# A change to a kernel

A Trainium2 kernel in Tile. Each change is traced through the code before it is run; then its result is given, and at the end why.

## The inputs

From the reference program:

~~~python
D_MODEL = 1024
BATCH = 1
SEQ = 256
DEPTH = 1
DEC_BATCH = 1
DEC_SEQ = 256
PAST_LEN = 128
HEAD_DIM = 64
N_HEADS_A = 8
N_KV_A = 2
WIN_A = 128
DILATED_GROUPS = ((128, 1), (512, 4), (2048, 16))
HB_PER_GROUP = 4
N_HEADS_B = HB_PER_GROUP * len(DILATED_GROUPS)
N_HEADS_M = 4
HEAD_DIM_M = 128
N_MEM = 256
D_FF = 4 * D_MODEL
NUM_BUCKETS = 32
MAX_DIST = 1024
N_BIAS_HEADS = N_HEADS_A + N_HEADS_B
EPS = 1e-6
NEG = -1e30
W_A = N_HEADS_A * HEAD_DIM
W_KV_A = N_KV_A * HEAD_DIM
W_B = N_HEADS_B * HEAD_DIM
W_B_OUT = HB_PER_GROUP * HEAD_DIM
W_M = N_HEADS_M * HEAD_DIM_M
IN_SPLITS = (W_A, W_KV_A, W_KV_A, W_B, W_B, W_B, W_M, D_MODEL, D_MODEL, D_MODEL)
N_IN = sum(IN_SPLITS)
kernel_name = "hybrid_gated_local_dilated_memory_encoder"
_drawn_inputs = setup_inputs
def setup_inputs(seed: int = 0) -> dict:
    key = jax.random.key(seed)
    ks = jax.random.split(key, 20)
    f32 = jnp.float32
    def dense(k, shape):
        return jax.random.normal(k, shape, f32) * (shape[-2] ** -0.5)
    def gain(k, shape):
        return 1.0 + 0.1 * jax.random.normal(k, shape, f32)
    return {
        "x_prompt": jax.random.normal(ks[0], (BATCH, SEQ, D_MODEL), f32),
        "x_sample": jax.random.normal(ks[1], (DEC_BATCH, DEC_SEQ, D_MODEL), f32),
        "mem_prompt": jax.random.normal(ks[2], (BATCH, N_MEM, D_MODEL), f32),
        "mem_sample": jax.random.normal(ks[3], (DEC_BATCH, N_MEM, D_MODEL), f32),
        "rel_bias": 0.5 * jax.random.normal(ks[4], (NUM_BUCKETS, N_BIAS_HEADS), f32),
        "norm1_g": gain(ks[5], (DEPTH, D_MODEL)),
        "w_in": dense(ks[6], (DEPTH, D_MODEL, N_IN)),
        "mem_norm_g": gain(ks[7], (DEPTH, D_MODEL)),
        "w_mem_kv": dense(ks[8], (DEPTH, D_MODEL, 2 * W_M)),
        "sink_logit": 0.5 * jax.random.normal(ks[9], (DEPTH, N_HEADS_A), f32),
        "w_branch_a": dense(ks[10], (DEPTH, W_A, D_MODEL)),
        "w_branch_b": dense(ks[11], (DEPTH, W_B_OUT, D_MODEL)),
        "w_branch_m": dense(ks[12], (DEPTH, W_M, D_MODEL)),
        "w_out": dense(ks[13], (DEPTH, D_MODEL, D_MODEL)),
        "norm2_g": gain(ks[14], (DEPTH, D_MODEL)),
        "w_up": dense(ks[15], (DEPTH, D_MODEL, D_FF)),
        "w_down": dense(ks[16], (DEPTH, D_FF, D_MODEL)),
        "final_norm_g": gain(ks[17], (D_MODEL,)),
    }
def setup_inputs(seed=0):
    import zlib
    import numpy as np
    out = dict(_drawn_inputs(seed))
    spreads = {}
    factors = {'mem_norm_g': 6.249, 'sink_logit': 42.251, 'rel_bias': 3.676}
    for name, (base, spread) in spreads.items():
        noise = np.random.default_rng([zlib.crc32(name.encode()), seed]).standard_normal(out[name].shape)
        drawn = base * np.exp(spread * noise) if base else spread * noise
        out[name] = __import__('jax').numpy.asarray(drawn.astype(out[name].dtype))
    for name, factor in factors.items():
        out[name] = (out[name] * factor).astype(out[name].dtype)
    return out
~~~

## The kernel

This version passes the check below.

~~~python
import math
from contextlib import ExitStack
import numpy as np
import concourse.bass as bass
import concourse.tile as tile
from concourse import mybir
from concourse._compat import with_exitstack
F32 = mybir.dt.float32
F32R = mybir.dt.float32r
AF = mybir.ActivationFunctionType
ALU = mybir.AluOpType
AX = mybir.AxisListType
P = 128
D = 1024
KD = D // P
T = 512
NT = T // P
S = 256
EPS = 1e-6
NEG = -1e30
DIL = 4
NH_A, NH_B = 8, 4
NPH = 2 * DIL - 1
PH = 128
HD, HD_M = 64, 128
def _t5_bucket(rel):
    half = 16
    ret = (rel > 0).astype(np.int32) * half
    n = np.abs(rel)
    max_exact = half // 2
    large = max_exact + (np.log(np.maximum(n, 1) / max_exact) / np.log(1024 / max_exact)
                         * (half - max_exact)).astype(np.int32)
    large = np.minimum(large, half - 1)
    return (ret + np.where(n < max_exact, n, large)).astype(np.int32)
def _constants():
    n = np.arange(PH) - 63
    off = DIL * n[None, :] + np.arange(NPH)[:, None] - (DIL - 1)
    oh = np.zeros((36, NPH, PH), np.float32)
    b = _t5_bucket(off)
    for i in range(32):
        oh[i] = b == i
    oh[32] = np.abs(off) > 128
    oh[33] = np.abs(off) > 64
    oh[34] = 0.0
    oh[35] = off % 16 != 0
    neg = np.zeros((4, 20), np.float32)
    for kind, (h0, n) in enumerate(((0, 8), (8, 4), (12, 4), (16, 4))):
        neg[kind, h0:h0 + n] = NEG
    return oh, neg
class InOrder:
    def __init__(self, tc, engine):
        self.tc, self.engine = tc, engine
    def __getattr__(self, name):
        method = getattr(self.engine, name)
        def call(*args, **kw):
            return self.tc.keep_in_program_order(method(*args, **kw))
        return call
@with_exitstack
def encoder_kernel(ctx: ExitStack, tc: tile.TileContext, a: dict, out: bass.AP):
    nc = tc.nc
    V, A, E = (InOrder(tc, e) for e in (nc.vector, nc.scalar, nc.tensor))
    G, SP = nc.gpsimd, nc.sync
    sb = ctx.enter_context(tc.tile_pool(name="sb", bufs=1))
    ps = ctx.enter_context(tc.tile_pool(name="ps", bufs=8, space=bass.MemoryType.PSUM))
    dr = ctx.enter_context(tc.tile_pool(name="dr", bufs=1, space=bass.MemoryType.DRAM))
    cnt = [0]
    def nm(s):
        cnt[0] += 1
        return f"{s}{cnt[0]}"
    def s4(s="s"):
        return sb.tile([P, 2, T], F32R, tag="s4", name=nm(s), bufs=20)
    def h2(s="h", dt=F32):
        return sb.tile([P, T], dt, tag="h2", name=nm(s), bufs=20)
    def bank(s="ps"):
        return ps.tile([P, 512], F32, tag="ps", name=nm(s))
    def const(s, shape, dt=F32):
        return sb.tile(shape, dt, name=s, tag=s, bufs=1)
    def small(s, n, bufs=6):
        return sb.tile([P, n], F32, tag=s, name=nm(s), bufs=bufs)
    def f(x):
        return x.bitcast(F32)
    def wide(s):
        return sb.tile([P, 512], F32, tag="bias", name=nm(s), bufs=3, padded_shape=[P, 768])
    PHS = ((0, 4), (4, NPH))
    oh = [wide("oh") for _ in PHS]
    ones = const("ones", [P, P])
    V.memset(ones, 1.0)
    gains = const("gains", [P, 3, KD])
    SP.dma_start(gains, a["gains"])
    ident = const("ident", [P, P])
    tab = const("tab", [36, 20])
    sink = const("sink", [P, NH_A])
    mhalf = const("mhalf", [P, NT])
    V.memset(mhalf, -0.5)
    def load_consts():
        SP.dma_start(ident, a["ident"])
        SP.dma_start(tab[0:32], a["rel_bias"])
        SP.dma_start(tab[32:36], a["neg"])
        SP.dma_start(sink, bass.AP(tensor=a["sink"].tensor, offset=a["sink"].offset, ap=[[0, P], [1, NH_A]]))
        for (f0, f1), o in zip(PHS, oh):
            SP.dma_start(o[0:36, :(f1 - f0) * PH], a["onehot"][:, f0 * PH:f1 * PH])
    p = bank("warm")
    for i in range(12):
        E.matmul(p[:, :P], ones, ones, start=True, stop=True)
    units = []
    def unit(fn, *srcs):
        units.append((fn, srcs))
    def raw_tile():
        return sb.tile([P, 1024], F32, tag="raw", name=nm("raw"), bufs=2)
    def w_tile():
        return sb.tile([P, 1024], F32R, tag="w", name=nm("w"), bufs=10)
    sub = [V]
    def halves(raw, hi, lo, c):
        A.activation(hi[:, c], raw[:, c], AF.Copy)
        sub[0].tensor_tensor(lo[:, c], raw[:, c], f(hi[:, c]), op=ALU.subtract)
    def chunk(src, n=1024):
        raw, hi, lo = raw_tile(), w_tile(), w_tile()
        SP.dma_start(raw[:, :n], src)
        halves(raw, hi, lo, slice(0, n))
        return hi, lo
    ahead = [1]
    def run():
        need = [(i, s) for i, (_, srcs) in enumerate(units) for s in srcs]
        got, at = [[] for _ in units], 0
        done = 0
        for i, (fn, srcs) in enumerate(units):
            done += len(srcs)
            for fetch in (True, False):
                while at < min(len(need), done + (0 if fetch else ahead[0])):
                    u, s = need[at]
                    got[u].append(chunk(*s))
                    at += 1
                if fetch:
                    fn(*got[i])
    def mm3(o, wh, wl, xh, xl, first, last):
        E.matmul(o, wh, xh, start=first, stop=False)
        E.matmul(o, wh, xl, start=False, stop=False)
        E.matmul(o, wl, xh, start=False, stop=last)
    def fm(w, X, o):
        n = len(X)
        for k in range(n):
            c = slice(k * P, (k + 1) * P)
            mm3(o, w[0][:, c], w[1][:, c], X[k][:, 0], X[k][:, 1], k == 0, k == n - 1)
    def tm(X, srcs, n, after):
        kk = KD // len(srcs)
        banks = []
        def step(w, i, ts=range(NT)):
            if i == 0:
                banks.extend(bank() for _ in range(NT))
            for t in ts:
                for j in range(kk):
                    k = i * kk + j
                    c = slice(t * P, (t + 1) * P)
                    wc = slice(j * n, (j + 1) * n)
                    mm3(banks[t][:, :n], X[k][:, 0, c], X[k][:, 1, c], w[0][:, wc], w[1][:, wc],
                        k == 0, k == KD - 1)
                if i == len(srcs) - 1:
                    after(t, banks[t][:, :n])
        return [(lambda w, ts=range(NT), i=i: step(w, i, ts), (src, kk * n)) for i, src in enumerate(srcs)]
    def two(src, hi, lo, scale=None):
        A.activation(hi, src, AF.Copy, scale=1.0 if scale is None else scale)
        if scale is None:
            V.tensor_tensor(lo, src, f(hi), op=ALU.subtract)
        else:
            V.scalar_tensor_tensor(lo, src, scale, f(hi), op0=ALU.mult, op1=ALU.subtract)
    def square(accs, r, k, keep=False):
        q = h2("sq") if keep else r
        A.activation(q, r, AF.Square)
        if k < 2:
            accs.append(q)
        else:
            (G, V)[k % 2].tensor_tensor(accs[k % 2], accs[k % 2], q, op=ALU.add)
    def rstd_of(accs, name):
        p = bank()
        for t in range(NT):
            for i in range(2):
                E.matmul(p[:, t:t + 1], accs[i][:, t * P:(t + 1) * P], ones[:, 0:1], start=(i == 0), stop=(i == 1))
        ms = const(name + "ms", [P, NT])
        V.tensor_scalar(ms, p[:, :NT], 1.0 / D, EPS, op0=ALU.mult, op1=ALU.add)
        rp = const(name + "rp", [P, NT])
        G.tensor_tensor(rp, ms, mhalf, op=ALU.pow)
        dg = h2(name + "d")
        V.tensor_tensor(dg.rearrange("p (t c) -> p t c", c=P),
                        ident.unsqueeze(1).to_broadcast([P, NT, P]),
                        rp.unsqueeze(2).to_broadcast([P, NT, P]), op=ALU.mult)
        return rp, dg
    def rows_of(dg):
        p = bank()
        E.matmul(p, ones, dg, start=True, stop=True)
        rf = h2("rf")
        A.activation(rf, p, AF.Copy)
        return rf
    XM, RM, RX, X = [], [], [], []
    MK, MV, mr, pk, xs = [], [], [], [], []
    later = []
    def mem_load(*ks):
        for k in ks:
            r = h2("mr")
            SP.dma_start(r, a["memT"][:, k])
            RM.append(r)
    def mem_split(*ks):
        for k in ks:
            x = s4("m")
            A.activation(x[:, 0], RM[k], AF.Copy, scale=gains[:, 1, k:k + 1])
            V.scalar_tensor_tensor(x[:, 1], RM[k], gains[:, 1, k:k + 1], f(x[:, 0]), op0=ALU.mult,
                                   op1=ALU.subtract)
            XM.append(x)
    def mem_k(w, i, j):
        k = 2 * i + j
        if k == 0:
            pk.extend(bank() for _ in range(4))
        x = XM[k]
        if k == 0:
            for n, (i, xi) in enumerate(((0, 0), (1, 0), (0, 1))):
                for h in range(4):
                    E.matmul(pk[h], w[i][:, h * P:(h + 1) * P], x[:, xi], start=(n == 0), stop=False)
            return
        for h in range(4):
            c = slice(j * 512 + h * P, j * 512 + (h + 1) * P)
            mm3(pk[h], w[0][:, c], w[1][:, c], x[:, 0], x[:, 1], k == 0, k == KD - 1)
    def x_load(*ks):
        for k in ks:
            r = h2("xr")
            SP.dma_start(r, a["xT"][:, k])
            RX.append(r)
    def mem_start():
        msq = []
        ws = [(raw_tile() if i < 2 else sb.tile([P, 1024], F32, tag="s4", name=nm("raw"), bufs=20),
               w_tile(), w_tile()) for i in range(3)]
        two = (slice(0, 512), slice(512, 1024))
        both = slice(0, 1024)
        def w_load(i, cs=(both,)):
            for c in cs:
                (SP if i else A).dma_start(ws[i][0][:, c], a["w_mem"][i][:, c])
        w_load(0, two)
        mem_load(0, 1, 2, 3)
        w_load(1)
        mem_load(4, 5)
        w_load(2)
        mem_load(6, 7)
        load_consts()
        x_load(0, 1, 2, 3)
        for k in range(2):
            halves(*ws[0], two[k])
            mem_split(k)
            mem_k(ws[0][1:], 0, k)
        mem_split(2, 3)
        halves(*ws[1], both)
        ws.append((raw_tile(), w_tile(), w_tile()))
        w_load(3)
        x_load(4, 5, 6, 7)
        mem_k(ws[1][1:], 1, 0)
        mem_k(ws[1][1:], 1, 1)
        mem_split(4, 5)
        halves(*ws[2], both)
        for k in range(4):
            square(msq, RM[k], k)
        mem_k(ws[2][1:], 2, 0)
        mem_k(ws[2][1:], 2, 1)
        mem_split(6, 7)
        for k in range(4, KD):
            square(msq, RM[k], k)
        halves(*ws[3], both)
        mem_k(ws[3][1:], 3, 0)
        rp, dg = rstd_of(msq, "m")
        return ws[3], rp, dg
    def mem_last(w, rp, dg):
        mem_k(w[1:], 3, 1)
        mr.extend((rp, rows_of(dg)))
    st = []
    unit(lambda: st.extend(mem_start()))
    unit(lambda: mem_last(*st))
    def mem_keys():
        for h in range(4):
            m = h2("mk")
            V.tensor_tensor(m, pk[h], mr[1], op=ALU.mult)
            MK.append(m)
    def mem_keys_split():
        for h in range(4):
            x = s4("mk")
            two(MK[h], x[:, 0], x[:, 1])
            MK[h] = x
    unit(mem_keys)
    def mem_v(t, p):
        m = s4("mv")
        two(p, m[:, 0], m[:, 1], mr[0][:, t:t + 1])
        MV.append(m)
    vu = tm(XM, [a["w_mem"][4 + i] for i in range(4)], 512, lambda t, p: later.append(lambda: mem_v(t, p)))
    def x_rows():
        xs.append(rows_of(xs[2][1]))
    def x_split(*ks):
        for k in ks:
            if k < KD:
                r = RX[k]
                V.scalar_tensor_tensor(r, r, gains[:, 0, k:k + 1], xs[3], op0=ALU.mult, op1=ALU.mult)
            if k:
                r, x = RX[k - 1], s4("x")
                A.activation(x[:, 0], r, AF.Copy)
                V.tensor_tensor(x[:, 1], r, f(x[:, 0]), op=ALU.subtract)
                X.append(x)
    def x_squares():
        for k in range(KD):
            square(xs, RX[k], k, True)
    unit(x_squares)
    unit(*vu[0])
    scr = dr.tile([20, NPH, 64, PH], F32, name="scr")
    def tables():
        for (f0, f1), o in zip(PHS, oh):
            w = (f1 - f0) * PH
            p = bank()
            E.matmul(p[0:20, :w], tab, o[0:36, :w], start=True, stop=True)
            ts = wide("tb")
            V.tensor_copy(ts[0:20, :w], p[0:20, :w])
            tbs.append(ts)
    tbs = []
    def spread():
        for (f0, f1), ts in zip(PHS, tbs):
            for ph in range(f0, f1):
                n = 20 if ph == NPH // 2 else 12
                c = slice((ph - f0) * PH, (ph - f0 + 1) * PH)
                G.dma_start(scr[0:n, ph], ts[0:n, c].unsqueeze(1).to_broadcast([n, 64, PH]))
    unit(tables)
    unit(lambda: xs.append(rstd_of(xs, "x")))
    held = []
    unit(lambda w: (held.append(w), vu[1][0](w, (0, 1))), vu[1][1])
    unit(spread)
    unit(x_rows)
    unit(lambda: x_split(0, 1))
    unit(lambda: vu[1][0](held[0], (2, 3)))
    unit(lambda: x_split(2, 3, 4))
    unit(lambda: ahead.__setitem__(0, 2))
    unit(*vu[2])
    unit(lambda: x_split(5, 6, 7, 8))
    unit(*vu[3])
    def bias_rows(dst, h, hstep, nh, ph, nph):
        copy = 64 * PH
        src = bass.AP(tensor=scr.tensor, offset=scr.offset + (h * NPH + ph) * copy + 63,
                      ap=[[PH - 1, 64], [hstep * NPH * copy, nh], [copy, nph], [1, 64]])
        SP.dma_start(dst.rearrange("p h (r j) -> p h r j", j=64), src)
    def sm_tile():
        return sb.tile([P, 2, 384], F32, tag="sp", name=nm("sp"), bufs=3)
    def bias_tile():
        return sb.tile([P, 2, 384], F32, tag="bias", name=nm("bias"), bufs=3)
    biases = []
    def fetch_bias(h, dilated):
        bt = bias_tile()
        for rq in range(4):
            i, rl = divmod(rq, 2)
            ro = slice(rl * 64, (rl + 1) * 64)
            bias_rows(bt[ro, i:i + 1, :S], 8 * dilated + h, 1, 1, 3 - rq, 4)
            if dilated:
                bias_rows(bt[ro, i:i + 1, S:].rearrange("p i (g k) -> p (i g) k", g=2), 12 + h, 4, 2, 3, 1)
        biases.append(bt)
    def exps(s, src, w, st, scale=1.0):
        for i in range(2):
            A.activation(s[:, i, :w], src(i), AF.Exp, bias=st[:, i:i + 1], scale=scale,
                         accum_out=st[:, 2 + i:3 + i])
    def norm(s, w, st):
        V.reciprocal(st[:, 6:8], st[:, 2:4])
        G.tensor_tensor(s[:, :, :w], s[:, :, :w], st[:, 6:8].unsqueeze(2).to_broadcast([P, 2, w]), op=ALU.mult)
    def turn(s, k0, n):
        b = bank("tp")
        for k in range(n):
            for i in range(2):
                E.transpose(b[:, (2 * k + i) * P:(2 * k + i + 1) * P], s[:, i, (k0 + k) * P:(k0 + k + 1) * P],
                            ident)
        return b
    OM, OA, OB = [None] * 4, [None] * 4, [None] * 2
    q_m, q_a, k_a, VA, VB, V12, QB = {}, {}, {}, [], [], {}, {}
    HALF = (slice(0, 64), slice(64, 128))
    def att_m(h, b):
        r = {}
        def s0():
            q = q_m[h]
            p = bank("sc").rearrange("p (i k) -> p i k", i=2)
            for i in range(2):
                c, k = slice(b * S + i * P, b * S + (i + 1) * P), slice(b * S, (b + 1) * S)
                mm3(p[:, i], q[:, 0, c], q[:, 1, c], MK[h][:, 0, k], MK[h][:, 1, k], True, True)
            s, st = sm_tile(), small("st", 8)
            sc = HD_M ** -0.5
            V.tensor_reduce(st[:, 4:6], p, axis=AX.X, op=ALU.max)
            V.tensor_scalar(st[:, 0:2], st[:, 4:6], -sc, None, op0=ALU.mult)
            exps(s, lambda i: p[:, i], S, st, sc)
            r["s"], r["norm"] = s, lambda: norm(s, S, st)
        def s1():
            r["t"] = turn_two(r["s"])
        def s2():
            o = bank("o")
            for k in range(2):
                v, c, t = MV[2 * b + k], slice(h * P, (h + 1) * P), r["t"][:, :, k * S:(k + 1) * S]
                mm3(o[:, :S], v[:, 0, c], v[:, 1, c], t[:, 0], t[:, 1], k == 0, k == 1)
            if b == 0:
                OM[h] = s4("om")
            c = slice(b * S, (b + 1) * S)
            two(o[:, :S], OM[h][:, 0, c], OM[h][:, 1, c])
        return s0, lambda: r["norm"](), s1, s2
    def split_q(p, scale):
        QQ = s4("qq")
        for e in range(2):
            A.activation(QQ[HALF[e], e], p[HALF[e]], AF.Copy, scale=scale)
        for e in range(2):
            u, l = HALF[e], HALF[1 - e]
            V.scalar_tensor_tensor(QQ[l, e], p[u], scale, f(QQ[u, e]), op0=ALU.mult, op1=ALU.subtract)
        return QQ
    def split_k(p):
        KK, KL = s4("kk"), h2("kl", F32R)
        for e in range(2):
            for d in range(2):
                A.activation(KK[HALF[d], e], p[HALF[e]], AF.Copy)
        for e in range(2):
            V.tensor_tensor(KL[HALF[e]], p[HALF[e]], f(KK[HALF[e], e]), op=ALU.subtract)
        return KK, KL
    def scores(o, QQ, KKL, e, b, i):
        KK, KL = KKL
        c = slice(b * S + i * P, b * S + (i + 1) * P)
        k = slice(b * S, (b + 1) * S)
        E.matmul(o, QQ[:, e, c], KK[:, e, k], start=True, stop=False)
        E.matmul(o, QQ[HALF[e], e, c], KL[HALF[e], k], start=False, stop=True)
    def turn_two(s):
        t = sb.tile([P, 2, 512], F32R, tag="pT", name=nm("pT"), bufs=2)
        two(turn(s, 0, 2), t[:, 0], t[:, 1])
        return t
    def values(o, v, t, k, last):
        for n in range(2):
            E.matmul(o, v[k], t[:, n, k * S:(k + 1) * S], start=(k == n == 0), stop=last and n == 1)
    def head_out(o, r, O, e, b):
        if b == 0:
            r["sum"] = h2("sum")
        x = h2("lo")
        A.activation(x[HALF[0], :S], o[HALF[1], :S], AF.Copy)
        V.tensor_tensor(r["sum"][HALF[e], b * S:(b + 1) * S], o[HALF[0], :S], x[HALF[0], :S], op=ALU.add)
        if b:
            h = r["sum"][HALF[e]]
            G.tensor_copy(O[HALF[e], 0], h)
            G.tensor_tensor(O[HALF[e], 1], h, f(O[HALF[e], 0]), op=ALU.subtract)
    def att_a(j, e):
        both = {}
        h = j + 4 * e
        def one(b):
            r = {}
            def s0():
                if b == 0:
                    both["bias"] = biases.pop(0)
                p = bank("sc").rearrange("p (i k) -> p i k", i=2)
                s, st = sm_tile(), small("st", 8)
                for i in range(2):
                    scores(p[:, i], q_a[j], k_a[0], e, b, i)
                for i in range(2):
                    V.tensor_tensor_reduce(s[:, i, :S], p[:, i], both["bias"][:, i, :S], scale=1.0,
                                           scalar=sink[:, h:h + 1], op0=ALU.add, op1=ALU.max,
                                           accum_out=st[:, 4 + i:5 + i])
                V.tensor_scalar(st[:, 0:2], st[:, 4:6], -1.0, None, op0=ALU.mult)
                exps(s, lambda i: s[:, i, :S], S, st)
                A.activation(st[:, 4:6], st[:, 0:2], AF.Exp, bias=sink[:, h:h + 1])
                V.tensor_tensor(st[:, 2:4], st[:, 2:4], st[:, 4:6], op=ALU.add)
                r["s"], r["norm"] = s, lambda: norm(s, S, st)
            def s1():
                r["t"] = turn_two(r["s"])
            def s2():
                o = bank("o")
                for k in range(2):
                    values(o[:, :S], [VA[2 * b + i][:, e] for i in range(2)], r["t"], k, k == 1)
                if OA[j] is None:
                    OA[j] = s4("oa")
                head_out(o, both, OA[j], e, b)
            return s0, lambda: r["norm"](), s1, s2
        return [one(b) for b in range(2)]
    def att_b(j, e):
        both = {}
        h = 2 * j + e
        pr = HALF[e]
        def one(b):
            r = {}
            def s0():
                if b == 0:
                    both["bias"] = biases.pop(0)
                s, st = sm_tile(), small("st", 8)
                for i in range(2):
                    p = bank("sc")
                    scores(p[:, :S], QB[j, 0, 0], QB[j, 0, 1], e, b, i)
                    for rl in range(2):
                        c = slice(b * S + i * P + rl * 64, b * S + i * P + rl * 64 + 64)
                        for g in range(2):
                            E.matmul(p[HALF[rl], S + g * 64:S + (g + 1) * 64],
                                     QB[j, 1 + g, 0][pr, c], QB[j, 1 + g, 1][pr, c], start=True, stop=True)
                    V.tensor_tensor_reduce(s[:, i], p[:, :384], both["bias"][:, i], scale=1.0, scalar=NEG,
                                           op0=ALU.add, op1=ALU.max, accum_out=st[:, 4 + i:5 + i])
                V.tensor_scalar(st[:, 0:2], st[:, 4:6], -1.0, None, op0=ALU.mult)
                exps(s, lambda i: s[:, i], 384, st)
                r["s"], r["norm"] = s, lambda: norm(s, 384, st)
            def s1():
                r["t"] = turn_two(r["s"])
                r["t2"] = h2("pT")
                V.tensor_copy(r["t2"][:, :S], turn(r["s"], 2, 1)[:, :S])
            def s2():
                o = bank("o")
                v = [VB[2 * b + k][:, h] for k in range(2)]
                values(o[:, :S], v, r["t"], 0, False)
                for rk in range(4):
                    c = slice(rk * 64, (rk + 1) * 64)
                    E.matmul(o[HALF[0], c], V12[b, rk][:, h * 64:(h + 1) * 64], r["t2"][:, c], start=False,
                             stop=False)
                values(o[:, :S], v, r["t"], 1, True)
                if OB[j] is None:
                    OB[j] = s4("ob")
                head_out(o, both, OB[j], e, b)
            return s0, lambda: r["norm"](), s1, s2
        return [one(b) for b in range(2)]
    def flush(n=2):
        for fn in later[:n]:
            fn()
        del later[:n]
    def proj(src, use):
        def go(w):
            p = bank()
            fm(w, X, p)
            later.append(lambda: use(p))
        return go, (src,)
    QS = HD ** -0.5
    def put(d, k, scale=1.0):
        def use(p):
            d[k] = h2("q")
            A.activation(d[k], p, AF.Copy, scale=scale)
        return use
    def put_split(d, k, how, *args):
        return lambda p: d.__setitem__(k, how(p, *args))
    def split_m(p):
        x = s4("qm")
        two(p, x[:, 0], x[:, 1])
        return x
    P_m = [proj(a["w_qm"][h], put_split(q_m, h, split_m)) for h in range(4)]
    P_a = [proj(a["w_a"][j], put_split(q_a, j, split_q, QS)) for j in range(4)]
    P_ka = proj(a["w_a"][4], put_split(k_a, 0, split_k))
    P_b = []
    for j in range(2):
        P_b += [proj(a["w_b"][6 * j], put_split(QB, (j, 0, 0), split_q, QS)),
                proj(a["w_b"][6 * j + 1], put_split(QB, (j, 0, 1), split_k))]
        P_b += [proj(a["w_b"][6 * j + 2 * g + n], put(QB, (j, g, n), 1.0 if n else QS))
                for g in (1, 2) for n in range(2)]
    GM = {}
    P_gm = [proj(a["w_g"][ff, 2], put(GM, ff)) for ff in range(KD)]
    def put_v1(t, p):
        if t % 2 == 0:
            va = h2("va", F32R)
            VA.extend(va.rearrange("p (t e n) -> p t e n", t=2, e=2)[:, i] for i in range(2))
        vb = h2("vb", F32R).rearrange("p (h n) -> p h n", h=4)
        VB.append(vb)
        for v, src, n in ((VA[t], p[:, :P], 2), (vb, p[:, P:384], 4)):
            two(src.rearrange("p (h n) -> p h n", h=n), v[:, :, :64], v[:, :, 64:])
    def put_v12(t, p):
        b, i = divmod(t, 2)
        for rl in range(2):
            v = sb.tile([P, S], F32, tag="v12", name=nm("v12"), bufs=8)
            A.activation(v[HALF[0]], p[HALF[rl], :S], AF.Copy)
            V.tensor_copy(v[HALF[1]], p[HALF[rl], S:])
            V12[b, 2 * i + rl] = v
    def delayed(put):
        return lambda t, p: later.append(lambda: put(t, p))
    P_v1 = tm(X, [a["w_v1"][i] for i in range(4)], 384, delayed(put_v1))
    P_v2 = tm(X, [a["w_v2"][i] for i in range(4)], 512, delayed(put_v12))
    att = ([att_m(h, b) for h in range(4) for b in range(2)]
           + [u for j in range(4) for e in range(2) for u in att_a(j, e)]
           + [u for j in range(2) for e in range(2) for u in att_b(j, e)])
    fill = (P_m[1:2] + [P_ka] + P_m[2:3] + P_a[0:1] + P_m[3:4] + P_v1
            + P_a[1:2] + P_v2 + P_a[2:3] + P_b[0:3] + P_a[3:4] + P_b[3:9]
            + P_b[9:12] + P_gm)
    wanted = [(j + 4 * e, 0) for j in range(4) for e in range(2)] + [(h, 1) for h in range(4)]
    unit(lambda: flush(9))
    unit(mem_keys_split)
    unit(lambda: ahead.__setitem__(0, 3))
    unit(lambda: sub.__setitem__(0, G))
    unit(*P_m[0])
    unit(flush)
    unit(*fill.pop(0))
    for n in range(len(att) + 3):
        if n % 2 == 0 and n >= 4 and wanted:
            unit(lambda hd=wanted.pop(0): fetch_bias(*hd))
        for stage, lag in ((3, 3), (1, 1), (2, 2), (0, 0)):
            if 0 <= n - lag < len(att):
                unit(att[n - lag][stage])
        unit(flush)
        if fill:
            unit(*fill.pop(0))
    unit(lambda: flush(9))
    unit(lambda: sub.__setitem__(0, V))
    while fill:
        unit(*fill.pop(0))
        unit(flush)
    MG, wb, sg = [], [], {}
    def gate(w, ff, br):
        p = bank()
        fm(w, X, p)
        g = h2("g")
        A.activation(g, p, AF.Sigmoid)
        sg[ff, br] = g
    def branches(w, *more):
        ff = len(MG)
        if more:
            wb[:] = more
        A.activation(GM[ff], GM[ff], AF.Sigmoid)
        sg[ff, 2] = GM[ff]
        c0 = (ff % 4) * 256
        parts = ((w[0][:, :512], w[1][:, :512], OA), (wb[0][0][:, c0:c0 + 256], wb[0][1][:, c0:c0 + 256], OB),
                 (w[0][:, 512:], w[1][:, 512:], OM))
        for br, (wh, wl, O) in enumerate(parts):
            p = bank()
            fm((wh, wl), O, p)
            V.tensor_tensor(sg[ff, br], p, sg[ff, br], op=ALU.mult)
        eng = V if ff == KD - 1 else G
        eng.tensor_tensor(sg[ff, 0], sg[ff, 0], sg[ff, 1], op=ALU.add)
        eng.tensor_tensor(sg[ff, 0], sg[ff, 0], sg[ff, 2], op=ALU.add)
        MG.append(sg[ff, 0])
    M = []
    def merge(*ks):
        for k in ks:
            x = s4("mg")
            A.activation(x[:, 0], MG[k], AF.Copy)
            (V, G)[k % 2 if k < KD - 1 else 0].tensor_tensor(x[:, 1], MG[k], f(x[:, 0]), op=ALU.subtract)
            M.append(x)
    for ff in range(KD):
        for br in range(2):
            unit(lambda w, ff=ff, br=br: gate(w, ff, br), (a["w_g"][ff, br],))
        if ff == KD - 1:
            unit(lambda: merge(*range(KD - 1)))
        unit(branches, (a["w_bam"][ff],), *([(a["w_bb"][ff // 4],)] if ff % 4 == 0 else []))
    unit(lambda: merge(KD - 1))
    X1, H = [], []
    def out_proj(w):
        ff = len(H)
        r = h2("xr")
        A.dma_start(r, a["xT"][:, ff])
        p = bank()
        fm(w, M, p)
        V.tensor_tensor(r, p, r, op=ALU.add)
        X1.append(r)
        x = s4("h")
        A.activation(x[:, 0], r, AF.Copy, scale=gains[:, 2, ff:ff + 1])
        V.scalar_tensor_tensor(x[:, 1], r, gains[:, 2, ff:ff + 1], f(x[:, 0]), op0=ALU.mult,
                               op1=ALU.subtract)
        H.append(x)
    for ff in range(KD):
        unit(out_proj, (a["w_o"][ff],))
    acc = {}
    ss = const("ss", [P, NT, 2])
    rr = const("rr", [P, NT])
    def turn_x1(t, hh):
        b = bank("tp")
        for i in range(4):
            E.transpose(b[:, i * P:(i + 1) * P], X1[4 * hh + i][:, t * P:(t + 1) * P], ident)
        acc[t, hh] = h2("acc")
        A.activation(acc[t, hh], b, AF.Copy)
        A.activation(wide("junk"), b, AF.Square, accum_out=ss[:, t, hh:hh + 1])
    def inv_ms():
        V.tensor_tensor(rr, ss[:, :, 0], ss[:, :, 1], op=ALU.add)
        V.tensor_scalar(rr, rr, 1.0 / D, EPS, op0=ALU.mult, op1=ALU.add)
        V.reciprocal(rr, rr)
    U = {}
    def up(w, qq, ff):
        p = bank()
        fm(w, H, p)
        r = h2("r")
        A.activation(r, p, AF.Relu)
        V.tensor_tensor(r, r, r, op=ALU.mult)
        u = s4("u")
        A.activation(u[:, 0], r, AF.Copy)
        V.tensor_tensor(u[:, 1], r, f(u[:, 0]), op=ALU.subtract)
        U.setdefault(qq, []).append(u)
    gf = []
    fs = const("fs", [P, NT, 3])
    fr = const("fr", [P, NT])
    def load_gf():
        for hh in range(2):
            g = wide("gf")
            A.dma_start(g, bass.AP(tensor=a["gf"].tensor, offset=a["gf"].offset + hh * T, ap=[[0, P], [1, T]]))
            gf.append(g)
    def add_down(t, hh, p, last=False):
        y = acc[t, hh]
        V.scalar_tensor_tensor(y, p, rr[:, t:t + 1], y, op0=ALU.mult, op1=ALU.add)
        if last:
            A.activation(wide("junk"), y, AF.Square, accum_out=fs[:, t, 0:1])
            V.tensor_tensor(y, y, gf[hh], op=ALU.mult)
    def final(t, c, n):
        r = fr[:, t:t + 1]
        V.tensor_reduce(r, fs[:, t, :n], axis=AX.X, op=ALU.add)
        V.tensor_scalar(r, r, 1.0 / D, EPS, op0=ALU.mult, op1=ALU.add)
        G.tensor_tensor(r, r, mhalf[:, 0:1], op=ALU.pow)
        V.tensor_tensor(acc[t, 1][:, c], acc[t, 1][:, c], gf[1][:, c], op=ALU.mult)
        A.activation(acc[t, 0], acc[t, 0], AF.Copy, scale=r)
        V.tensor_scalar(acc[t, 1], acc[t, 1], r, None, op0=ALU.mult)
        for hh in range(2):
            (A, SP)[hh].dma_start(out[t * P:(t + 1) * P, hh * 512:(hh + 1) * 512], acc[t, hh])
    def last_down(*ws):
        flush(NT)
        Uq = U[3]
        for t in range(NT):
            c = slice(t * P, (t + 1) * P)
            cols = ((0, 512),) if t < NT - 1 else ((0, 256), (256, 512))
            for part, (n0, n1) in enumerate(cols):
                p = bank()[:, :n1 - n0]
                for k in range(KD):
                    wh, wl = ws[k // 2]
                    w = slice((k % 2) * 512 + n0, (k % 2) * 512 + n1)
                    mm3(p, Uq[k][:, 0, c], Uq[k][:, 1, c], wh[:, w], wl[:, w], k == 0, k == KD - 1)
                y = acc[t, 1][:, n0:n1]
                V.scalar_tensor_tensor(y, p, rr[:, t:t + 1], y, op0=ALU.mult, op1=ALU.add)
                A.activation(wide("junk")[:, n0:n1], y, AF.Square, accum_out=fs[:, t, 1 + part:2 + part])
                if n1 < 512:
                    V.tensor_tensor(y, y, gf[1][:, n0:n1], op=ALU.mult)
            final(t, slice(n0, n1), 1 + len(cols))
    for qq in range(4):
        for ff in range(KD):
            unit(lambda w, qq=qq, ff=ff: up(w, qq, ff), (a["w_up"][8 * qq + ff],))
            if qq == 0:
                unit(lambda ff=ff: turn_x1(ff // 2, ff % 2))
        if qq == 0:
            unit(inv_ms)
            unit(load_gf)
        uq = U.setdefault(qq, [])
        if qq == 3:
            unit(lambda: ahead.__setitem__(0, 4))
        for hh in range(2):
            srcs = [a["w_dn"][qq, hh, i] for i in range(4)]
            if qq == 3 and hh:
                unit(last_down, *[(s,) for s in srcs])
            else:
                def after(t, p, hh=hh, qq=qq):
                    if qq < 3:
                        add_down(t, hh, p)
                    else:
                        later.append(lambda: add_down(t, hh, p, True))
                for u in tm(uq, srcs, 512, after):
                    unit(*u)
    run()
def _tokens(x):
    return x.reshape(S // DIL, DIL, D).transpose(1, 0, 2).reshape(S, D)
def _cols(w, n):
    return w.reshape(KD, P, n, P).transpose(2, 1, 0, 3).reshape(n, P, KD * P)
def _rows(w):
    return w.reshape(4, 2, P, -1).transpose(0, 2, 1, 3).reshape(4, P, -1)
def _layout(i):
    w = i["w_in"][0]
    at = np.cumsum([0, 512, 128, 128, 768, 768, 768, 512, 1024, 1024, 1024])
    qa, ka, va, qb, kb, vb, qm, ga, gb, gm = (w[:, at[n]:at[n + 1]] for n in range(10))
    o = {}
    x = np.concatenate([_tokens(i["x_prompt"]), _tokens(i["x_sample"])])
    o["xT"] = x.T.reshape(KD, P, T).transpose(1, 0, 2)
    m = np.concatenate([i["mem_prompt"][0], i["mem_sample"][0]])
    o["memT"] = m.T.reshape(KD, P, T).transpose(1, 0, 2)
    o["gains"] = np.stack([i["norm1_g"][0], i["mem_norm_g"][0], i["norm2_g"][0]]).reshape(3, KD, P).transpose(2, 0, 1)
    o["gf"] = i["final_norm_g"].reshape(1, D)
    o["sink"] = i["sink_logit"].reshape(1, NH_A)
    o["rel_bias"] = i["rel_bias"]
    o["ident"] = np.eye(P, dtype=np.float32)
    oh, neg = _constants()
    o["onehot"] = oh.reshape(36, NPH * PH)
    o["neg"] = neg
    wm = i["w_mem_kv"][0]
    o["w_mem"] = np.concatenate([_rows(wm[:, :512]), _rows(wm[:, 512:])])
    o["w_qm"] = _cols(qm, 4)
    qap = qa.reshape(D, 2, 4, 64).transpose(0, 2, 1, 3).reshape(D, 512)
    o["w_a"] = _cols(np.concatenate([qap, ka], 1), 5)
    o["w_v1"] = _rows(np.concatenate([va, vb[:, :256]], 1))
    o["w_v2"] = _rows(vb[:, 256:])
    tiles = []
    for j in range(2):
        for g in range(3):
            c = slice(g * 256 + j * P, g * 256 + (j + 1) * P)
            tiles += [qb[:, c], kb[:, c]]
    o["w_b"] = _cols(np.concatenate(tiles, 1), 12)
    o["w_g"] = np.stack([_cols(g, 8) for g in (ga, gb, gm)], 1)
    wa = i["w_branch_a"][0].reshape(2, 4, 64, D).transpose(1, 0, 2, 3).reshape(4, P, 8, P)
    wm = i["w_branch_m"][0].reshape(4, P, 8, P)
    o["w_bam"] = np.concatenate([wa, wm]).transpose(2, 1, 0, 3).reshape(8, P, 8 * P)
    o["w_bb"] = i["w_branch_b"][0].reshape(2, P, 2, 4, P).transpose(2, 1, 3, 0, 4).reshape(2, P, 8 * P)
    o["w_o"] = _cols(i["w_out"][0], 8)
    o["w_up"] = _cols(i["w_up"][0], 32)
    o["w_dn"] = i["w_down"][0].reshape(4, 4, 2, P, 2, 512).transpose(0, 4, 1, 3, 2, 5).reshape(4, 2, 4, P, 1024)
    return {k: np.ascontiguousarray(v) for k, v in o.items()}
def kernel(**inputs):
    import concourse.bacc as bacc
    from concourse.bass_utils import run_bass_kernel_spmd
    nc = bacc.Bacc("TRN2", target_bir_lowering=False, num_devices=1)
    arrays, args = {}, {}
    for name, v in _layout({k: np.asarray(v) for k, v in inputs.items()}).items():
        arrays["in_" + name] = v
        args[name] = nc.dram_tensor("in_" + name, v.shape, mybir.dt.from_np(v.dtype), kind="ExternalInput").ap()
    out = nc.dram_tensor("out", (T, D), F32, kind="ExternalOutput").ap()
    with tile.TileContext(nc) as tc:
        encoder_kernel(tc, args, out)
    r = run_bass_kernel_spmd(nc, [arrays], core_ids=[0])
    y = np.asarray(r.results[0]["out"]).reshape(2, DIL, S // DIL, D).transpose(0, 2, 1, 3).reshape(2, 1, S, D)
    return np.ascontiguousarray(y[0]), np.ascontiguousarray(y[1])
~~~

## The check

Each version is built for the chip and then run in the instruction-level simulator with its race detector on. The run must end, and the outputs must be finite and agree with the reference within bounds. A version can fail by a data race, a semaphore race, a deadlock, NaN or inf, wrong values, a read of memory that it has not written, or a refusal by the build. The simulator fills memory that was never written with NaN and refuses most reads of bytes that still belong to an earlier tile. Tile gives a tile its slot at its first write; tiles of one tag take their slots in the order in which the code first writes them, while other ready work may be reordered; a deadlock over slots is found when the kernel is built.

## Change 1, to the kernel above

~~~diff
--- before.py
+++ after.py
@@ -303,7 +303,7 @@
             square(xs, RX[k], k, True)
     unit(x_squares)
     unit(*vu[0])
-    scr = dr.tile([20, NPH, 64, PH], F32, name="scr")
+    scr = dr.tile([20, NPH, PH], F32, name="scr")
     def tables():
         for (f0, f1), o in zip(PHS, oh):
             w = (f1 - f0) * PH
@@ -318,7 +318,7 @@
             for ph in range(f0, f1):
                 n = 20 if ph == NPH // 2 else 12
                 c = slice((ph - f0) * PH, (ph - f0 + 1) * PH)
-                G.dma_start(scr[0:n, ph], ts[0:n, c].unsqueeze(1).to_broadcast([n, 64, PH]))
+                G.dma_start(scr[0:n, ph], ts[0:n, c])
     unit(tables)
     unit(lambda: xs.append(rstd_of(xs, "x")))
     held = []
@@ -333,9 +333,8 @@
     unit(lambda: x_split(5, 6, 7, 8))
     unit(*vu[3])
     def bias_rows(dst, h, hstep, nh, ph, nph):
-        copy = 64 * PH
-        src = bass.AP(tensor=scr.tensor, offset=scr.offset + (h * NPH + ph) * copy + 63,
-                      ap=[[PH - 1, 64], [hstep * NPH * copy, nh], [copy, nph], [1, 64]])
+        src = bass.AP(tensor=scr.tensor, offset=scr.offset + (h * NPH + ph) * PH,
+                      ap=[[1, 64], [hstep * NPH * PH, nh], [PH, nph], [1, 64]])
         SP.dma_start(dst.rearrange("p h (r j) -> p h r j", j=64), src)
     def sm_tile():
         return sb.tile([P, 2, 384], F32, tag="sp", name=nm("sp"), bufs=3)
@@ -394,28 +393,34 @@
             c = slice(b * S, (b + 1) * S)
             two(o[:, :S], OM[h][:, 0, c], OM[h][:, 1, c])
         return s0, lambda: r["norm"](), s1, s2
+    def by64(x):
+        return x.rearrange("p (r j) -> p r j", j=64)
+    def turned(x):
+        x = by64(x)
+        return bass.AP(tensor=x.tensor, offset=x.offset + 63, ap=[*x.ap[:-1], [-1, 64]])
     def split_q(p, scale):
         QQ = s4("qq")
         for e in range(2):
-            A.activation(QQ[HALF[e], e], p[HALF[e]], AF.Copy, scale=scale)
+            A.activation(by64(QQ[HALF[e], e]), turned(p[HALF[e]]), AF.Copy, scale=scale)
         for e in range(2):
             u, l = HALF[e], HALF[1 - e]
-            V.scalar_tensor_tensor(QQ[l, e], p[u], scale, f(QQ[u, e]), op0=ALU.mult, op1=ALU.subtract)
+            V.scalar_tensor_tensor(by64(QQ[l, e]), turned(p[u]), scale, by64(f(QQ[u, e])), op0=ALU.mult,
+                                   op1=ALU.subtract)
         return QQ
     def split_k(p):
-        KK, KL = s4("kk"), h2("kl", F32R)
+        KK, KL = s4("kk"), s4("kl")
         for e in range(2):
             for d in range(2):
                 A.activation(KK[HALF[d], e], p[HALF[e]], AF.Copy)
         for e in range(2):
-            V.tensor_tensor(KL[HALF[e]], p[HALF[e]], f(KK[HALF[e], e]), op=ALU.subtract)
+            for d in range(2):
+                V.tensor_tensor(KL[HALF[d], e], p[HALF[e]], f(KK[HALF[d], e]), op=ALU.subtract)
         return KK, KL
     def scores(o, QQ, KKL, e, b, i):
-        KK, KL = KKL
         c = slice(b * S + i * P, b * S + (i + 1) * P)
         k = slice(b * S, (b + 1) * S)
-        E.matmul(o, QQ[:, e, c], KK[:, e, k], start=True, stop=False)
-        E.matmul(o, QQ[HALF[e], e, c], KL[HALF[e], k], start=False, stop=True)
+        for n, K in enumerate(KKL):
+            E.matmul(o, QQ[:, e, c], K[:, e, k], start=(n == 0), stop=(n == 1))
     def turn_two(s):
         t = sb.tile([P, 2, 512], F32R, tag="pT", name=nm("pT"), bufs=2)
         two(turn(s, 0, 2), t[:, 0], t[:, 1])
@@ -428,7 +433,8 @@
             r["sum"] = h2("sum")
         x = h2("lo")
         A.activation(x[HALF[0], :S], o[HALF[1], :S], AF.Copy)
-        V.tensor_tensor(r["sum"][HALF[e], b * S:(b + 1) * S], o[HALF[0], :S], x[HALF[0], :S], op=ALU.add)
+        V.tensor_tensor(turned(r["sum"][HALF[e], b * S:(b + 1) * S]), by64(o[HALF[0], :S]), by64(x[HALF[0], :S]),
+                        op=ALU.add)
         if b:
             h = r["sum"][HALF[e]]
             G.tensor_copy(O[HALF[e], 0], h)
@@ -517,10 +523,10 @@
             later.append(lambda: use(p))
         return go, (src,)
     QS = HD ** -0.5
-    def put(d, k, scale=1.0):
+    def put(d, k, scale=1.0, query=False):
         def use(p):
             d[k] = h2("q")
-            A.activation(d[k], p, AF.Copy, scale=scale)
+            A.activation(by64(d[k]), turned(p) if query else by64(p), AF.Copy, scale=scale)
         return use
     def put_split(d, k, how, *args):
         return lambda p: d.__setitem__(k, how(p, *args))
@@ -535,7 +541,7 @@
     for j in range(2):
         P_b += [proj(a["w_b"][6 * j], put_split(QB, (j, 0, 0), split_q, QS)),
                 proj(a["w_b"][6 * j + 1], put_split(QB, (j, 0, 1), split_k))]
-        P_b += [proj(a["w_b"][6 * j + 2 * g + n], put(QB, (j, g, n), 1.0 if n else QS))
+        P_b += [proj(a["w_b"][6 * j + 2 * g + n], put(QB, (j, g, n), 1.0 if n else QS, not n))
                 for g in (1, 2) for n in range(2)]
     GM = {}
     P_gm = [proj(a["w_g"][ff, 2], put(GM, ff)) for ff in range(KD)]
~~~

### Trace

**Step 1. The hunks in order.**
- `scr` shrinks from `[20, NPH, 64, PH]` to `[20, NPH, PH]`. `spread` writes one copy of each row.
- `bias_rows` reads with steps `[1, 64]`, `[.., nh]`, `[PH, nph]`, `[1, 64]`, with no `+ 63`.
- New helpers `by64` and `turned` (a hand-built AP with step -1 over 64 columns).
- `split_q` writes QQ with its columns reversed inside each block of 64.
- `split_k`: KL moves from tag `h2` (`[P, T]`) to tag `s4` (`[P, 2, T]`) and is written in both halves for each e.
- `scores`: the second matmul contracts 128 rows instead of 64.
- `head_out` writes `sum` through `turned`.
- `put` gains `query`. `P_b` passes `not n`.

**Step 2. Does the bias still match its query?** Before, row p read flat position 63 + 127p + j, which is copy p, column 63 - p + j. Now row p reads column p + j, which is the old row 63 - p. So row p must hold query 63 - p of its block of 64. The largest column is 63 + 63 = 126, below PH = 128, and every `ph` row read (0 to 6 for heads 0 to 11, 3 for heads 12 to 19) is written by `spread`. `split_q` and the `put` of group queries reverse each block of 64. Keys stay unreversed, and the j index of the bias is unreversed. Rows of scores, softmax, and then columns of `o` keep the reversed order, and `turned(r["sum"][...])` puts query 63 - j back. The sink is per head and has no query index. The values agree.

**Step 3. `turned` as an operand.** `p[HALF[e]]` is `[64, 512]`, and `by64` makes it `[64, 8, 64]`. Dim 0 keeps its row step. The last dim starts at +63 and steps -1, so it reaches 63 down to 0 and stays inside the row. The Trainium skill takes partitions from dim 0 alone and later dims as element steps along the partition, which this pattern respects. For `S` = 256 columns the shape is `[64, 4, 64]` on output and both inputs. No fault is visible here.

**Step 4. `scores` with the full KL.** QQ[u, e] is hi(q) and QQ[l, e] is the remainder. KL now holds lo(k) in both halves, so the second matmul gives (hi q + lo q)·lo k. The subtraction pairs `p[HALF[e]]` with `f(KK[HALF[d], e])`, a copy of the same rows, and all 128 rows of both e are written before the read. Values are a little more accurate than before.

**Step 5. Does tag `s4`, with `bufs=20`, still hold every live tile?** Each `split_k` now takes two `s4` slots: one extra for `k_a`, one for each `QB[j, 0, 1]`. Live tiles are counted in code order. At the start of the attention loop: X 8, MV 4, MK 4, q_m0, for 17. The flush at turn n uses the projection popped at n - 1, except around `P_v1` and `P_v2`, whose four puts take two flushes.

- n=0: q_m1, 18. n=1: `att[1]` s0 ends q_m0 and MK0, then KK and KL enter, 18. n=2: q_m2, 19.
- n=3: stage 3 runs first, so OM0 enters, 20. Then q_m1 and MK1 end, q_a0 enters, 19. n=4: q_m3, 20.
- n=5: stage 3 of `att[2]` writes OM1 as the 21st tile, before `att[5]` s0, the last reader of q_m2 and MK2.

**Step 6. Does n=5 already hang?** OM1's first write is `A.activation(hi, ...)`. The matmuls of `att[5]` s0 sit on the PE, whose order is kept separately. The PE ahead of them needs the transposes of `att[3]`, whose normalization was issued at n=4. The banks are four for `P_v1`, then o, tp, sc: 7 of 8. The PE therefore reaches `att[5]` s0 with ACT waiting, and q_m2 and MK2 are released. It stalls but ends, so a count of 21 alone is not proof.

**Step 7. The middle turns.** After n=5: 19. n=7 adds OM2 (20) and ends q_m3 and MK3 (18). n=9 adds OM3 (19). By n=10 MV ends and q_a1 enters: X 8, KK and KL 2, OM 4, q_a0, q_a1 = 16. OA[j] gets its first bytes from `G.tensor_copy(O[HALF[e], 0], h)` only when b is 1: OA0 at n=12, OA1 at n=16, OA2 at n=20, OA3 at n=24.

- n=15: q_a2 and the first QB query (`P_b[0]`) enter, q_a1 has ended: 17.
- n=16: OA1 and then KK, KL of QB j=0: 20.
- n=18: q_a3 would be 21. q_a2 ends at `att[19]` s0 on the PE, and nothing before it on the PE waits for the q_a3 write, so this also resolves.
- n=20: OA2 is again the 21st. The next tiles to end are q_a3 and `k_a`'s KK and KL at `att[23]` s0, n=23.
- n=22: the QB j=1 query (`P_b[6]`) queues behind OA2. `att[23]` s0 on the PE needs work issued before that flush, so these three slots can still come free.

**Step 8. n=23, the flush of `P_b[7]`.** After `att[23]` s0 the live tiles are X 8, OM 4, OA0 to OA2 3, QB j=0 three (qq, kk, kl), QB j=1 qq: 19. `split_k` adds KK: 20. Its KL is the 21st. Which tile ends next? X is read by the gates, OM and OA by `branches`, all later. QB j=0 is read by units 24 to 27, so it ends only with the PE matmuls of `att[27]` s0 at n=27.

**Step 9. Can the PE reach `att[27]` s0 while KL waits?** KL's first write is `V.tensor_tensor(KL[HALF[d], e], ...)`, and `V` is an `InOrder` engine. Behind it on Vector stands `V.tensor_tensor_reduce(s[:, i], p[:, :384], ...)` of `att[24]` s0 at n=24. At n=26 the PE has `turn_two` of `att[24]`, which transposes that `s`. Its transposes come before the matmuls of `att[27]` in PE order, and `E` is `InOrder` too. The cycle is: KL needs a slot from QB j=0; QB j=0 needs `att[27]` s0 on the PE; the PE needs the transposes of `att[24]`; those need a Vector reduce behind KL. Unlike n=5, the PE cannot pass.

**Step 10. Does the old count agree?** With KL in `h2`, n=23 holds 19, and OA3 at n=24 makes exactly 20. QB j=0 then ends at n=27 before OB0 at n=28. The old kernel fits with no slot to spare. `h2` loses three tiles and is only relieved.

**Step 11. Remaining places.** The single-copy `scr` is ordered through tile tracking of `scr`, written by `spread` units before the first `fetch_bias`. SBUF totals do not grow, since pool sizes stay fixed.

**Step 12. Weighing.** The reversal arithmetic holds. The slot cycle in tag `s4` is met on every schedule that keeps each engine's program order, and the build should find it before any value is computed. The forecast is a deadlock over the 20 `s4` slots, at the KL of the second dilated key tile.

Verdict before the run: it deadlocks (chance of passing: 6 in 100).

### Result

The version deadlocked.

~~~text
DeadlockException: Deadlock detected!
Tile kl417_2279 (needed by I-2284, InstTensorTensor from kernel.py::56) is waiting for a slot of tag 's4' of pool 'sb' (bufs=20); all of that tag's slots are held by kk322_1774, kk416_2278, kl323_1775, oa245_1374, oa300_1665, oa355_1961, om146_808, om173_951, om193_1081, om217_1224, qq309_1699, qq402_2208, x81_438, x82_454, x83_458, x84_462, x91_502, x92_506, x93_510, x94_513.
Tile bias450_2475 (needed by I-2476, InstDMACopy from kernel.py::338) is waiting for a slot of tag 'bias' of pool 'sb' (bufs=3); all of that tag's slots are held by bias368_2023, bias394_2165, bias422_2319.
Tile raw463_2557 (needed by I-2560, InstDMACopy from kernel.py::118) is waiting for a slot of tag 'raw' of pool 'sb' (bufs=2); all of that tag's slots are held by raw433_2396, raw447_2469.
If the tiles on a line above must be live at the same time, raise bufs= for their tag or give some of them another tag.
  line 794, in kernel: with tile.TileContext(nc) as tc:
~~~

## Trying a fix

Steps 8 and 9 found it: `kl417` is KL of `P_b[7]`, a 21st `s4` tile beside `kk416`, while `qq309`, `kk322` and `kl323` await `att[27]`. KL must leave `s4`; two `h2` tiles, one per e, preserve the 128-row contraction.

~~~diff
--- before.py
+++ after.py
@@ -409,5 +409,5 @@
         return QQ
     def split_k(p):
-        KK, KL = s4("kk"), s4("kl")
+        KK, KL = s4("kk"), [h2("kl", F32R) for e in range(2)]
         for e in range(2):
             for d in range(2):
@@ -415,11 +415,12 @@
         for e in range(2):
             for d in range(2):
-                V.tensor_tensor(KL[HALF[d], e], p[HALF[e]], f(KK[HALF[d], e]), op=ALU.subtract)
+                V.tensor_tensor(KL[e][HALF[d]], p[HALF[e]], f(KK[HALF[d], e]), op=ALU.subtract)
         return KK, KL
     def scores(o, QQ, KKL, e, b, i):
         c = slice(b * S + i * P, b * S + (i + 1) * P)
         k = slice(b * S, (b + 1) * S)
-        for n, K in enumerate(KKL):
-            E.matmul(o, QQ[:, e, c], K[:, e, k], start=(n == 0), stop=(n == 1))
+        KK, KL = KKL
+        for n, K in enumerate((KK[:, e], KL[e])):
+            E.matmul(o, QQ[:, e, c], K[:, k], start=(n == 0), stop=(n == 1))
     def turn_two(s):
         t = sb.tile([P, 2, 512], F32R, tag="pT", name=nm("pT"), bufs=2)
~~~

Tag `s4` returns to the passing kernel's count, at most 20. Tag `h2` gains one tile per key tile over that kernel. Its attention peak is 17 of 20, as at n=27: VB 4, j=0 group tiles 4, j=1 group tiles 3, KL 4, then sum and one of lo and pT. Pool sizes are unchanged. The remaining risk is the reversed patterns of `turned`, which were built but whose values never ran; the arithmetic of steps 2 and 3 supports them. Chance of passing: 87 in 100.

The patched version passed the check.

The run confirms that the patched version, which was not run on a chip, builds and gives values within bounds. The patch cures the fault and keeps single-copy `scr`, the reversal and the 128-row product, adding no order. It gives up free `h2` slots. "KL must leave `s4`" is too strong: the message also offers raising `bufs=`. "Which were built" claims too much for `turned`: the failing build stopped while ordering the instructions, so the patched version is the first whose build finished with those patterns. No run tested `turned` alone or measured the 17 of 20, which is a hand count.

## Why change 1 failed

The deciding rule comes from the check's terms: a tile takes its slot at its first write, and tiles of one tag are first written in code order. A wait for a slot is harmless only while the reads that free one do not depend on work behind that first write on an `InOrder` engine.

Before the change, `KL` took an `h2` slot, so `s4` never needed more than its 20 in the attention turns.

On a chip. The build stops while the instructions are being ordered, so no program exists and nothing reaches a chip.

The trace in hindsight. Steps 8 and 9 hold and decided it. PE is in fact held sooner than step 9 needs: at n=25 `values` for `att[22]` reads the low part of `pT` that Vector writes behind KL.

The failing run settles the doubts of steps 6 and 7. OM1 and OA2 already hold slots in its message, so the 21st tiles at n=5 and n=20 did get through, as did the j=1 query of n=22. Step 7's "can still come free" for OA2 was thinly argued, since the norms issued after OA2 also run on `G`; what helps is that `G` is not wrapped in `InOrder`. The reversal arithmetic of steps 2 to 4 is supported by the pass of the patched version.

To carry over. When a change moves a tile to another tag, recount that tag's live tiles at each first write in code order. For any tile over the limit, check whether the last use that frees a slot depends on work queued behind that first write on an in-order engine, or on a later tile of the same tag.
